# A change to a kernel

A Trainium2 kernel in raw Bass. Each change is traced through the code before it is run; then its result is given, and at the end why.

## The inputs

From the reference program:

~~~python
D_MODEL = 1024
BATCH = 1
SEQ = 2048
DEPTH = 1
HEAD_DIM = 64
MIX_WIDTH = D_MODEL
A_WIDTH = MIX_WIDTH // 4
A_HEADS = A_WIDTH // HEAD_DIM
CHUNK = 128
B_WIDTH = MIX_WIDTH // 2
B_HEADS = B_WIDTH // HEAD_DIM
B_KV_HEADS = B_HEADS // 4
KV_WIDTH = B_KV_HEADS * HEAD_DIM
WINDOW = 128
BLOCK = WINDOW
N_BUCKETS = 32
MAX_DISTANCE = 128
C_WIDTH = MIX_WIDTH - A_WIDTH - B_WIDTH
CONV_WIDTH = 31
IN_WIDTH = 2 * A_WIDTH + B_WIDTH + 2 * KV_WIDTH + 2 * C_WIDTH
N_EXPERTS = 32
N_GROUPS = 4
EXPERTS_PER_GROUP = N_EXPERTS // N_GROUPS
TOP_K = 2
D_EXPERT = D_MODEL // 2
MOE_BLOCK = 128
ALPHA = (2 * DEPTH) ** 0.25
BETA = (8 * DEPTH) ** -0.25
LN_EPS = 1e-5
ADA_SCALE = 0.2
NEG_INF = -1e30
kernel_name = 'hybrid_gmlp_swa_conformer_grouped_moe_encoder'
_drawn_inputs = setup_inputs
def setup_inputs(seed: int = 0) -> dict:
    key = jax.random.key(seed)
    ks = iter(jax.random.split(key, 40))
    def nrm(shape, s=1.0):
        return s * jax.random.normal(next(ks), shape, jnp.float32)
    L = DEPTH
    return {
        'x': nrm((BATCH, SEQ, D_MODEL)),
        'c': nrm((BATCH, D_MODEL)),
        'ada_w': nrm((L, D_MODEL, 6 * D_MODEL), ADA_SCALE * D_MODEL ** -0.5),
        'ada_b': nrm((L, 6 * D_MODEL), 0.02),
        'w_in': nrm((L, D_MODEL, IN_WIDTH), D_MODEL ** -0.5),
        'b_in': nrm((L, IN_WIDTH), 0.02),
        'gmlp_ln_g': 1.0 + nrm((L, A_WIDTH), 0.02),
        'gmlp_ln_b': nrm((L, A_WIDTH), 0.02),
        'gmlp_ws': nrm((L, A_HEADS, CHUNK, CHUNK), CHUNK ** -0.5),
        'gmlp_bs': 1.0 + nrm((L, A_HEADS, CHUNK), 0.02),
        'attn_sink': nrm((L, B_HEADS), 0.5),
        'conv_w': nrm((L, CONV_WIDTH, C_WIDTH), CONV_WIDTH ** -0.5),
        'conv_b': nrm((L, C_WIDTH), 0.02),
        'conv_ln_g': 1.0 + nrm((L, C_WIDTH), 0.02),
        'conv_ln_b': nrm((L, C_WIDTH), 0.02),
        'w_out': nrm((L, MIX_WIDTH, D_MODEL), BETA * MIX_WIDTH ** -0.5),
        'b_out': nrm((L, D_MODEL), 0.02),
        'ln_mix_g': 1.0 + nrm((L, D_MODEL), 0.02),
        'ln_mix_b': nrm((L, D_MODEL), 0.02),
        'w_gate': nrm((L, N_EXPERTS, D_MODEL, D_EXPERT), D_MODEL ** -0.5),
        'w_up': nrm((L, N_EXPERTS, D_MODEL, D_EXPERT), D_MODEL ** -0.5),
        'w_down': nrm((L, N_EXPERTS, D_EXPERT, D_MODEL), BETA * D_EXPERT ** -0.5),
        'ln_ffn_g': 1.0 + nrm((L, D_MODEL), 0.02),
        'ln_ffn_b': nrm((L, D_MODEL), 0.02),
        'rel_bias': nrm((N_BUCKETS, B_HEADS), 0.5),
        'router_w': nrm((D_MODEL, N_EXPERTS), D_MODEL ** -0.5),
        'router_bias': nrm((N_EXPERTS,), 0.01),
    }
def setup_inputs(seed=0):
    import zlib
    import numpy as np
    out = dict(_drawn_inputs(seed))
    spreads = {}
    factors = {'gmlp_ln_g': 3.631,
     'gmlp_ln_b': 4.599,
     'gmlp_bs': 3.406,
     'attn_sink': 8.0,
     'conv_ln_g': 3.731,
     'conv_ln_b': 6.593,
     'ln_ffn_g': 2.827,
     'ln_ffn_b': 2.91}
    for name, (base, spread) in spreads.items():
        noise = np.random.default_rng([zlib.crc32(name.encode()), seed]).standard_normal(out[name].shape)
        drawn = base * np.exp(spread * noise) if base else spread * noise
        out[name] = __import__('jax').numpy.asarray(drawn.astype(out[name].dtype))
    for name, factor in factors.items():
        out[name] = (out[name] * factor).astype(out[name].dtype)
    return out
~~~

## The kernel

This version passes the check below. Parts that the changes do not touch are left out, as marked.

~~~python
import math
from contextlib import ExitStack
import numpy as np
import concourse.bass as bass
from concourse import mybir
ALU = mybir.AluOpType
ACT = mybir.ActivationFunctionType
AX = mybir.AxisListType
F32 = mybir.dt.float32
F32R = mybir.dt.float32r
I32 = mybir.dt.int32
P = 128
D = 1024
SEQ = 2048
TILES = SEQ // P
DC = D // P
HD = 64
# ... lines 18 to 47 left out
PAD_TILES = 2
RING = 4
# ... lines 50 to 128 left out
    for sem, value in waits:
# ... lines 130 to 166 left out
def project_tokens(nc, io, keep):
    with ExitStack() as ctx:
        def sb(name, shape, dt=F32):
            return ctx.enter_context(nc.sbuf_tensor(name, shape, dt))
        def sem(name):
            keep["done_semaphores"].append(nc.alloc_semaphore(name=name))
            return keep["done_semaphores"][-1]
# ... lines 174 to 220 left out
        banks = [ctx.enter_context(nc.psum_tensor(f"proj_bank{b}", [P, HALF], F32)) for b in range(8)]
# ... lines 222 to 275 left out
        block = ctx.enter_context(nc.Block())
        @block.sync
        def _(sp):
# ... lines 279 to 341 left out
            for n in range(UNITS):
# ... lines 343 to 354 left out
                if h == 0 and r in (11, 19):
                    part = 0 if r == 11 else 1
                    sp.wait_ge(rows_ready, part + 1)
                    sp.dma_start(io["mods"][2 * part:2 * part + 2, :].rearrange("a (b n) -> (a b) n", n=HALF),
                                 mod_rows[0:P:32, part, :]).then_inc(rows_stored, 16)
# ... lines 360 to 396 left out
        def _(pe):
# ... lines 398 to 401 left out
            for c in range(2):
                for hh in range(2):
                    rows, head = slice(HD * hh, HD * hh + HD), 2 * c + hh
                    out = banks[5][rows, c * P:(c + 1) * P]
# ... lines 406 to 429 left out
            def sum_late(i):
                part, k = divmod(i, DC)
# ... lines 432 to 519 left out
        def _(dve):
            tt, ts, stt, copy = (nc.vector.tensor_tensor, nc.vector.tensor_scalar, nc.vector.scalar_tensor_tensor,
# ... lines 522 to 526 left out
            def low(out, raw, high):
                return tt(out, raw, high, ALU.subtract)
# ... lines 529 to 531 left out
            for k in range(DC):
# ... lines 533 to 535 left out
                for half in range(2):
# ... lines 537 to 539 left out
                    else:
                        last = stt(ada_sum[half], piece, ada_silu[:, k:k + 1], ada_sum[half], ALU.mult, ALU.add)
# ... lines 542 to 550 left out
            def split_w(h, p, side):
                c = chunk_of(h, p, side)
                dve.wait_ge(w_high, c + 1)
                if CHUNK_KINDS[p][side] == QUERY:
                    stt(w_lo[side][:, :, :], w_raw[side][:, :, :], MINUS_SCALE, w_hi[side][:, :, :].bitcast(F32),
                        ALU.mult, ALU.subtract).then_inc(w_low, 1)
# ... lines 557 to 578 left out
            def convolve(h):
                for c in range(CC):
                    for tap in range(TAPS):
# ... lines 582 to 588 left out
                        else:
                            dve.wait_ge(conv_steps, done)
                            stt(out, y_source(h, c, tap), cw[:, c, tap:tap + 1], out, ALU.mult, ALU.add
# ... lines 592 to 605 left out
            def finish_sgu(macro):
# ... lines 607 to 613 left out
                for i in range(4):
                    bank = banks[V_BANKS[i // 2]]
                    last = ts(v_nat[:, i, :], bank[:, (i % 2) * A_W:(i % 2 + 1) * A_W], v_mean[:, i, 0:1],
                              v_rstd[:, i:i + 1], ALU.subtract, ALU.mult)
                last.then_inc(v_norm_ready, 1)
            def gate_sgu(macro):
                dve.wait_ge(mix_filled, macro + 1)
                dve.wait_ge(act_emptied, units_up_to(PER_HALF * (macro // 2) + 13 + 2 * (macro % 2), EMPTIED_BY_ACT))
                for c in range(2):
                    stt(tmp[:, c, :].rearrange("p (t n) -> p t n", n=P),
# ... lines 624 to 634 left out
            def centre(h):
                for w in range(len(LN_WINDOWS[h])):
                    n, at = LN_WINDOWS[h][w][1], windows_before(h, w)
                    dve.wait_ge(mean_filled, at + 1)
                    tt(conv[:, :, conv_cols(h, w)], conv[:, :, conv_cols(h, w)],
                       banks[LN_BANKS[w]][:, 0:n].unsqueeze(1).to_broadcast([P, CC, n]), ALU.subtract
# ... lines 641 to 665 left out
            for h in range(2):
                taps = convolve(h)
                for r in range(PER_HALF):
# ... lines 669 to 676 left out
                    if kind == VALUE:
# ... lines 678 to 684 left out
                        stt(y_win[:, p, at:at + HALF], bank[:, :], bias, sig[:, m, :], ALU.add, ALU.mult
                            ).then_inc(dve_emptied, 1)
                    elif kind == KEY:
                        dve.wait_ge(kq_high, units_up_to(n, (KEY, QUERY)))
                        cols = slice(HALF * macro, HALF * (macro + 1))
                        stt(k_all[:, 1, cols], bank[:, :], bias, k_all[:, 0, cols].bitcast(F32), ALU.add,
                            ALU.subtract).then_inc(dve_emptied, 1)
                    elif kind == QUERY:
# ... lines 693 to 695 left out
                        stt(q_stage[:, slot, 1, :].bitcast(F32R), bank[:, :], bias, q_stage[:, slot, 0, :], ALU.add,
                            ALU.subtract).then_inc(dve_emptied, 1)
# ... lines 698 to 716 left out
                    if h == 0 and r in (9, 18):
                        part = 0 if r == 9 else 1
                        dve.wait_ge(late_used, DC * (part + 1))
                        tt(mod_rows[:, part, :], banks[ADA_BANK][:, :], ada_b_rows[:, part, :], ALU.add
                           ).then_inc(rows_read, 1)
                        dve.wait_ge(rows_read, part + 1)
                        rows = slice(0, P // 2) if part == 0 else slice(0, P)
                        ts(mod_rows[rows, part, :], mod_rows[rows, part, :], 1.0, None, ALU.add
# ... lines 725 to 926 left out
        def _(pool):
            ps = nc.gpsimd
            for macro in range(MACROS):
                pool.wait_ge(v_eps_ready, macro + 1)
                ps.tensor_tensor(v_rstd[:, :], v_var[:, :], C["minus_half"].to_broadcast([P, 4]), ALU.pow
# ... lines 932 to 952 left out
def attend_tokens(nc, io, keep):
    with ExitStack() as ctx:
        def sb(name, shape, dt=F32):
            return ctx.enter_context(nc.sbuf_tensor(name, shape, dt))
        def sem(name):
            return ctx.enter_context(nc.semaphore(name))
# ... lines 959 to 966 left out
        x1_gain, x1_shift = sb("x1_gain", [P, D]), sb("x1_shift", [P, D])
# ... lines 968 to 977 left out
        r, xn, h2, x1 = (sb(n, [P, D]) for n in ("r", "xn", "h2", "x1"))
# ... lines 979 to 983 left out
        r_stat = sb("r_stat", [P, 20])
# ... lines 985 to 1000 left out
        last_h2, last_x1 = spent[:, 0:D], spent[:, D:2 * D]
        taken = 2 * D
        def scratch(rows, width):
            nonlocal taken
            taken += width
            return spent[0:rows, taken - width:taken]
# ... lines 1007 to 1011 left out
        S = [ctx.enter_context(nc.psum_tensor(f"psum_scores{g}", [P, HALF], F32)) for g in range(2)]
        W = [ctx.enter_context(nc.psum_tensor(f"psum_wo{g}", [P, HALF], F32)) for g in range(2)]
        T = [ctx.enter_context(nc.psum_tensor(f"psum_pT{g}", [P, HALF], F32)) for g in range(2)]
        O = ctx.enter_context(nc.psum_tensor("psum_o", [P, HALF], F32))
        M = ctx.enter_context(nc.psum_tensor("psum_misc", [P, HALF], F32))
        N, B = S[0], [S[1], W[0], W[1]]
        band_landed, rows_landed, router_landed = keep["band_landed"], sem("rows_landed"), sem("router_landed")
        wo_landed = [sem(f"wo_kept_landed_{k}") for k in range(DC)]
        bias_landed, x_biased = sem("bias_landed"), sem("x_biased")
        setup_steps = sem("setup_steps")
        q_landed = keep["q_landed"]
        yac_landed = [sem(f"yac_landed_{i}") for i in range(2)]
        x_landed = [sem(f"x_tile_landed_{i}") for i in range(2)]
        scores_filled, scores_read, sink_arg_ready = (
            sem("scores_filled"), sem("scores_read"), sem("sink_arg_ready"))
        exp_ready, sink_exp_ready, p_inv_ready, probs_ready = (
# ... lines 1028 to 1040 stand in the diff
        spare_steps, spare_cleared = sem("spare_steps"), sem("spare_cleared")
        carry_ready, sc_read, h2_steps = sem("carry_ready"), sem("sc_read"), sem("h2_steps")
        den_steps, out_steps = sem("den_steps"), sem("out_steps")
        token_ready, ids_scattered, route_kept = sem("token_ready"), keep["ids_scattered"], sem("route_kept")
        half_h2_ready = sem("last_half_h2_ready")
# ... lines 1046 to 1051 stand in the diff
            return (s - lag) // 2 if 0 <= s - lag < TILES and (s - lag) % 2 == 0 else None
        STEPS = TILES + 7
        def blocks_of_tile(t):
            return range(max(t - 1, 0), min(t + 2, TILES))
        def band_cols(t):
            first = max(t - 1, 0) - (t - 1)
            return slice(P * first, P * (first + len(blocks_of_tile(t))))
        block = ctx.enter_context(nc.Block())
        @block.sync
        def _(sp):
# ... lines 1062 to 1066 left out
            def load_out(t):
                if t >= 2:
                    sp.wait_ge(wo_filled, 2 * (t - 1))
                    sp.wait_ge(r_ready, 2 * (t - 1))
# ... lines 1071 to 1098 left out
            sp.dma_start(x1_gain[:, :], io["ln_mix_g"]).then_inc(rows_landed, 16)
            sp.dma_start(x1_shift[:, :], io["ln_mix_b"]).then_inc(rows_landed, 16)
            sp.dma_start(h2_gain[:, :], io["mods"][2:3, :].to_broadcast([P, D])).then_inc(rows_landed, 16)
            sp.dma_start(h2_shift[:, :], io["mods"][1:2, :].to_broadcast([P, D])).then_inc(rows_landed, 16)
            for s in range(STEPS):
                if s >= 2 and tile_at(s, -1) is not None:
                    load_q(s + 1)
                if (t := tile_at(s, 1)) is not None and t > 1:
                    load_out(t)
                if (t := tile_at(s, 3)) is not None and t < LAST:
                    if t == LAST - 1:
# ... lines 1110 to 1126 stand in the diff
            mm, tr = nc.tensor.matmul, nc.tensor.transpose
            def transpose_probs(t, i):
                n = len(blocks_of_tile(t))
                pe.wait_ge(probs_ready, B_HEADS * t + 2 * i + 2)
                if i > 0 or t > 0:
                    pe.wait_ge(pT_ready, 2 * (QPAIRS * t + i))
                if i == 0 and t >= 3:
                    pe.wait_ge(h2T_ready, 2 * (t - 2))
                for g in range(KV_HEADS):
# ... lines 1136 to 1138 left out
            def scores(t, i):
# ... lines 1140 to 1145 left out
                for at, (ql, kl) in enumerate(((0, 0), (0, 1), (1, 0))):
                    for g in range(KV_HEADS):
                        rows = slice(HD * g, HD * g + HD)
                        last = mm(S[g][:, 0:n], q[rows, t % 2, i, ql, :], k_all[rows, kl, keys],
# ... lines 1150 to 1158 left out
            def project(t, i):
                if i == 1:
                    pe.wait_ge(yb_low, t + 1)
                if i == 0:
                    pe.wait_ge(yac_landed[t % 2], 32 * (t // 2 + 1))
                    if t > 0:
                        pe.wait_ge(r_ready, 2 * t)
                for k in (2 * i, 2 * i + 1):
                    if t == 0:
                        pe.wait_ge(wo_landed[k], 16)
                    for half in range(2):
# ... lines 1170 to 1174 left out
                        if k == DC - 1:
                            last.then_inc(wo_filled, 1)
            def weigh(t, chunks):
# ... lines 1178 to 1182 left out
                for c, b in list(enumerate(blocks_of_tile(t)))[chunks.start:chunks.stop]:
                    for g in range(KV_HEADS):
                        rows = slice(HD * g, HD * g + HD)
                        last = mm(O[rows, :], v_all[:, b, rows],
# ... lines 1187 to 1189 left out
            def transpose_h2(t):
                rows = last_h2 if t == LAST else h2[:, :]
                if t == LAST:
                    pe.wait_ge(half_h2_ready, 1)
                else:
                    pe.wait_ge(h2_ready, t + 1)
# ... lines 1196 to 1198 left out
                for part in range(2):
                    if t == LAST and part == 1:
                        pe.wait_ge(h2_ready, TILES)
                    for i in range(4):
                        k = 4 * part + i
                        last = tr(T[part][:, i * P:(i + 1) * P], rows[:, k * P:(k + 1) * P], ident)
# ... lines 1205 to 1220 left out
            def positions(u):
                pe.wait_ge(router_ready, u + 1)
                pe.wait_ge(sc_ready, TILES if u >= LAST_PAIR - 1 else 2 * u + 3)
# ... lines 1224 to 1231 left out
            for s in range(STEPS):
# ... lines 1233 to 1244 left out
                if (u := pair_at(s, 6)) is not None and u < LAST_PAIR - 1:
# ... lines 1246 to 1252 left out
            positions(LAST_PAIR - 1)
            positions(LAST_PAIR)
# ... lines 1255 to 1263 left out
            pe.wait_ge(r_ready, 2 * TILES)
# ... lines 1265 to 1270 left out
            for part, width in enumerate((P, after_p)):
                last = mm(B[2][0:1, part * P:part * P + width], of_block[:, 2, part:part + 1], ident[:, 0:width],
# ... lines 1273 to 1275 left out
        def _(dve):
            tt, ts, stt, copy = (nc.vector.tensor_tensor, nc.vector.tensor_scalar, nc.vector.scalar_tensor_tensor,
# ... lines 1278 to 1280 left out
            def low(out, raw, high):
                return tt(out, raw, high, ALU.subtract)
# ... lines 1283 to 1308 left out
            def add_bias(t):
# ... lines 1310 to 1312 left out
                stt(x_tile[:, t % 2, :], x_tile[:, t % 2, :], ALPHA, out_bias[:, :], ALU.mult, ALU.add
                    ).then_inc(x_biased, 1)
            def residual(t):
                out_n.begin(t)
                dve.wait_ge(x_biased, t + 1)
                if t > 0:
                    dve.wait_ge(xn_ready, t)
                for half in range(2):
                    cols = slice(half * HALF, (half + 1) * HALF)
                    dve.wait_ge(wo_filled, 2 * t + half + 1)
                    tt(r[:, cols], x_tile[:, t % 2, cols], W[half][:, :], ALU.add).then_inc(r_ready, 1)
                for half in range(2):
                    cols = slice(half * HALF, (half + 1) * HALF)
                    dve.wait_ge(r_ready, 2 * t + half + 1)
                    last = nc.vector.bn_stats(r_stat[:, 6 * half:6 * half + 6], r[:, cols])
                last.then_inc(out_steps, out_n.one())
                dve.wait_ge(out_steps, out_n.now())
                nc.vector.bn_aggr(r_stat[:, 12:14], r_stat[:, 0:12]).then_inc(out_steps, out_n.one())
                dve.wait_ge(out_steps, out_n.now())
                ts(r_stat[:, 14:15], r_stat[:, 13:14], LN_EPS, None, ALU.add).then_inc(eps_ready, 1)
# ... lines 1333 to 1337 left out
            def shift_mean(t):
                dve.wait_ge(rstd_ready, t + 1)
                stt(r_stat[:, 16:17], r_stat[:, 12:13], -1.0, r_stat[:, 15:16], ALU.mult, ALU.mult
                    ).then_inc(shift_ready, 1)
            def modulate(t):
                dve.wait_ge(xn_ready, t + 1)
                if t > 0:
                    dve.wait_ge(h2_stored, 16 * t)
                    dve.wait_ge(h2T_filled, 2 * t)
                tt(h2[:, :], xn[:, :], h2_gain[:, :], ALU.mult).then_inc(h2_steps, 1)
                dve.wait_ge(h2_steps, t + 1)
                tt(h2[:, :], h2[:, :], h2_shift[:, :], ALU.add).then_inc(h2_ready, 1)
            def keep_x1(t):
                if t > 0:
                    dve.wait_ge(x1_stored, 16 * t)
                else:
                    dve.wait_ge(spare_cleared, 32 * PAD_TILES + 32)
                    dve.wait_ge(setup_steps, 7)
                tt(x1[:, :], xn[:, :], x1_gain[:, :], ALU.mult).then_inc(x1_steps, 1)
                dve.wait_ge(x1_steps, t + 1)
                tt(x1[:, :], x1[:, :], x1_shift[:, :], ALU.add).then_inc(x1_ready, 1)
            def place(u):
                by_group = carry[:, :].rearrange("p (i g) -> p g i", g=GROUPS)
                pos_n.begin(u)
                dve.wait_ge(pos_filled, u + 1)
                dve.wait_ge(sc_ready, min(2 * u + 4, TILES))
                tt(at_place[:, :, :, :], M[:, P:P + 2 * E].rearrange("p (i e) -> p i e", i=2).unsqueeze(2
                   ).to_broadcast([P, 2, 2, E]), chosen[:, :, :, :], ALU.mult).then_inc(pos_read, 1)
                tt(by_group, by_group, mask[:, 0, :].rearrange("p (g i) -> p g i", g=GROUPS), ALU.add
                   ).then_inc(pos_steps, pos_n.one())
                dve.wait_ge(pos_read, u + 1)
                places = route[:, :, 0:6].rearrange("p i (a b) -> p i a b", b=3)[:, :, :, 1]
                experts = route[:, :, 0:6].rearrange("p i (a b) -> p i a b", b=3)[:, :, :, 0]
                nc.vector.tensor_reduce(places, at_place[:, :, :, :], AX.X, ALU.add).then_inc(pos_steps, pos_n.one())
                dve.wait_ge(pos_steps, pos_n.now())
                tt(by_group, by_group, mask[:, 1, :].rearrange("p (g i) -> p g i", g=GROUPS), ALU.add
                   ).then_inc(carry_ready, 1)
                n_starts = SLOTS - 1
                tt(starts[:, :, :, :], C["block_starts"].unsqueeze(1).unsqueeze(1).to_broadcast([P, 2, 2, n_starts]),
                   places.unsqueeze(3).to_broadcast([P, 2, 2, n_starts]), ALU.is_le).then_inc(pos_steps, pos_n.one())
                dve.wait_ge(pos_steps, pos_n.now())
                nc.vector.tensor_reduce(n_before[:, :, :], starts[:, :, :, :], AX.X, ALU.add
                                        ).then_inc(pos_steps, pos_n.one())
                stt(row[:, :, :], experts, float(ROWS), places, ALU.mult, ALU.add
                    ).then_inc(pos_steps, pos_n.one())
                dve.wait_ge(pos_steps, pos_n.now())
                if u >= 2:
                    dve.wait_ge(ids_scattered[u % 2], 64 * (u // 2))
                stt(addr[:, u % 2], n_before[:, :, :], float(ROWS * E - ROWS), row[:, :, :], ALU.mult, ALU.add
                    ).then_inc(addr_ready, 1)
                copy(entry[:, u % 2, :, :, 1].bitcast(F32), route[:, :, 0:6].rearrange("p i (a b) -> p i a b", b=3)[:, :, :, 2]
                     ).then_inc(route_kept, 1)
                pos_n.end()
# ... lines 1391 to 1483 left out
            def advance(parts, count):
                for _ in range(count):
                    next(parts, None)
            def modulate_last():
                dve.wait_ge(pT_filled, B_HEADS * TILES)
                stt(last_h2, r[:, :], r_stat[:, 12:13], h2_gain[:, :], ALU.subtract, ALU.mult).then_inc(h2_steps, 1)
                dve.wait_ge(rstd_ready, TILES)
                dve.wait_ge(h2_steps, TILES)
                for half, done in enumerate((half_h2_ready, h2_ready)):
# ... lines 1493 to 1503 stand in the diff
                def after():
                    dve.wait_ge(table_steps, made.now())
                dve.wait_ge(counted, 1)
                copy(counts, N[0:E, 0:1]).then_inc(table_steps, made.one())
                after()
                ts(over, C["block_starts"][0:E, :], counts[:, 0:1], None, ALU.is_lt).then_inc(table_steps, made.one())
                after()
                nc.vector.tensor_reduce(n_blocks, over, AX.X, ALU.add).then_inc(table_steps, made.one())
                after()
# ... lines 1513 to 1517 left out
                tt(blocks_of, block_end, first_block, ALU.subtract).then_inc(table_steps, made.one())
# ... lines 1519 to 1534 left out
                tt(n_passed, number, n_passed, ALU.subtract).then_inc(table_steps, made.one())
                tt(n_all, block_end[:, E - 1:E].to_broadcast([P, 2]), number, ALU.subtract).then_inc(table_steps, made.one())
                after()
                stt(started, n_passed, 0.5, live, ALU.is_lt, ALU.mult).then_inc(table_steps, made.one())
                stt(column, n_passed, float(E), expert, ALU.mult, ALU.add).then_inc(table_steps, made.one())
                after()
                stt(coming, gu_slot, 4.0, started, ALU.mult, ALU.add).then_inc(table_steps, made.one())
                stt(now, expert, 8.0, started, ALU.mult, ALU.add).then_inc(table_steps, made.one())
                stt(column, column, C["dead_column"], live, ALU.subtract, ALU.mult).then_inc(table_steps, made.one())
# ... lines 1544 to 1552 left out
            parts = iter(())
            for s in range(TILES + 1):
                z, attn, out, scaled = (tile_at(s, lag) for lag in (0, 1, 2, 3))
                if (u := pair_at(s, 5)) is not None:
                    advance(parts, 40)
                    parts = router(u)
                for i in range(QPAIRS):
                    if z is not None:
                        read_scores(z, i)
                    if i == 0 and (u := pair_at(s, 7)) is not None:
                        place(u)
# ... lines 1564 to 1567 left out
                    if i == 2 and scaled is not None:
                        keep_x1(scaled)
                    if i in (0, 3):
                        advance(parts, 4)
                if z is not None:
                    invert_sums(z)
                advance(parts, 2)
# ... lines 1575 to 1580 left out
                if s == 2:
                    dve.wait_ge(rows_landed, 64)
                    tt(h2[:, :], x1_shift[:, :], h2_gain[:, :], ALU.mult).then_inc(setup_steps, 1)
                    dve.wait_ge(setup_steps, 3)
                    tt(h2_shift[:, :], h2_shift[:, :], h2[:, :], ALU.add).then_inc(setup_steps, 1)
                    tt(h2_gain[:, :], h2_gain[:, :], x1_gain[:, :], ALU.mult).then_inc(setup_steps, 1)
                    dve.wait_ge(setup_steps, 5)
                    for norm_row in (x1_gain, x1_shift):
                        ts(norm_row[:, :], norm_row[:, :], ALPHA, None, ALU.mult).then_inc(setup_steps, 1)
# ... lines 1590 to 1600 stand in the diff
            place(LAST_PAIR - 1)
            advance(parts, 40)
# ... lines 1603 to 1609 stand in the diff
            af = nc.scalar.activation
            def keep_probs(t, i):
                n = len(blocks_of_tile(t))
                for g in range(KV_HEADS):
                    act.wait_ge(pT_filled, 2 * (QPAIRS * t + i) + g + 1)
                    if t > 0 and i == 0:
                        act.wait_ge(o_filled, t)
                    nc.scalar.copy(pT[:, g, 0:n, i, :], T[g][:, 0:n * P].rearrange("p (a b) -> p a b", b=P)
                                   ).then_inc(pT_ready, 1)
# ... lines 1619 to 1635 left out
            for s in range(STEPS):
# ... lines 1637 to 1646 left out
                if route_of is not None:
                    for part in range(2):
                        act.wait_ge(h2T_filled, 2 * route_of + part + 1)
                        if route_of > 0:
                            act.wait_ge(parts_filled, route_of)
                        nc.scalar.copy(h2T[:, 4 * part:4 * part + 4, :], T[part][:, :].rearrange(
# ... lines 1653 to 1660 left out
                if attn is not None:
                    act.wait_ge(o_filled, attn + 1)
                    if attn >= 2:
                        act.wait_ge(wo_filled, 2 * (attn - 1))
# ... lines 1665 to 1668 left out
                if out is not None and out < LAST:
                    act.wait_ge(shift_ready, out + 1)
                    if out > 0:
                        act.wait_ge(x1_steps, out)
                        act.wait_ge(h2_ready, out)
                    af(xn[:, :], r[:, :], ACT.Identity, bias=r_stat[:, 16:17], scale=r_stat[:, 15:16]
                       ).then_inc(xn_ready, 1)
# ... lines 1676 to 1685 left out
        def _(pool):
            ps = nc.gpsimd
            nc.clear_and_free_semaphores(keep["done_semaphores"])
            spare = x1[:, :].bitcast(I32)
            pool.wait_ge(wo_landed[DC - 1], 16)
            ps.memset(spare, 0).then_inc(spare_steps, 1)
            pool.wait_ge(spare_steps, 1)
            for t in range(TILES, TILES + PAD_TILES):
                pool.dma_start(io["x1"][t], x1[:, :]).then_inc(spare_cleared, 16)
                pool.dma_start(io["h2"][t], x1[:, :]).then_inc(spare_cleared, 16)
            pool.wait_ge(spare_cleared, 32 * PAD_TILES)
            ps.tensor_copy(spare.rearrange("p (n k a) -> p n k a", a=2, k=P)[:, :, :, 0],
                           C["pad_rows"].unsqueeze(1).to_broadcast([P, LIST_COLS * ROWS // P // P, P])
                           ).then_inc(spare_steps, 1)
            pool.wait_ge(spare_steps, 2)
            pool.dma_start(io["list_clear"], spare).then_inc(spare_cleared, 16)
            pool.wait_ge(spare_cleared, 32 * PAD_TILES + 16)
            ps.tensor_scalar(spare[0:1, 0:2 * P].rearrange("p (k a) -> p k a", a=2)[:, :, 0], C["pad_rows"][0:1, :],
                             float(QUARTERS * P), None, ALU.add).then_inc(spare_steps, 1)
# ... lines 1705 to 1720 stand in the diff
                        pool.wait_ge(xn_ready, out)
                    ps.tensor_tensor(r_stat[:, 15:16], r_stat[:, 14:15], C["minus_half"], ALU.pow
                                     ).then_inc(rstd_ready, 1)
                if (u := pair_at(s, 7)) is not None:
                    if u >= 2:
                        pool.wait_ge(ids_scattered[u % 2], 64 * (u // 2))
                    ps.tensor_copy(entry[:, u % 2, :, :, 0], C["token_rows"][:, 2 * u:2 * u + 2].unsqueeze(2
                                   ).to_broadcast([P, 2, 2])).then_inc(token_ready, 1)
                    pool.wait_ge(token_ready, u + 1)
# ... lines 1730 to 1737 left out
def expert_tiles(nc):
    with ExitStack() as ctx:
        def sb(name, shape, dt=F32):
            return ctx.enter_context(nc.sbuf_tensor(name, shape, dt))
# ... lines 1742 to 1749 left out
def run_experts(nc, io, keep):
    with ExitStack() as ctx:
        def sb(name, shape, dt=F32):
            return ctx.enter_context(nc.sbuf_tensor(name, shape, dt))
        def sem(name):
            return ctx.enter_context(nc.semaphore(name))
# ... lines 1756 to 1767 left out
        first_list, first_index = sb("first_list", [P, 2], I32), sb("first_index", [P, 1], I32)
# ... lines 1769 to 1776 left out
        GU, Y = (ctx.enter_context(nc.psum_tensor(f"psum_{n}", [P, HALF], F32)) for n in ("gate_up", "y"))
        L = [ctx.enter_context(nc.psum_tensor(f"psum_{n}", [P, HALF], F32)) for n in ("row_numbers", "row_weights")]
        first_list_landed = sem("first_list_landed")
# ... lines 1780 to 1786 left out
        sum_ready, mean_ready, squares_ready, var_ready, rstd_ready, centred, out_ready = (
            sem("sum_ready"), sem("mean_ready"), sem("squares_ready"), sem("var_ready"), sem("rstd_ready"),
# ... lines 1789 to 1794 left out
        x_gathered = [sem(f"x_gathered_{i}") for i in range(RING)]
# ... lines 1796 to 1805 left out
        def blocks(engine, but=0):
            return table_value(engine, N_ALL, but, BLOCKS_MIN - but, BLOCKS_MAX - but)
        def parts_of(word):
            next_first, first = word & 1, (word >> 1) & 1
            return next_first, first, word >> 4, ((word >> 2) & 3).with_bounds(min_val=0, max_val=GU_SLOTS - 1)
        def in_ring(tile, j):
            return tile[:, bass.ds(j % RING, 1), :].rearrange("p a b -> p (a b)")
        def quarter_of(tile, q):
            return tile[ROWS * q:ROWS * (q + 1)]
# ... lines 1815 to 1820 stand in the diff
            for scattered in ids_scattered:
                sp.wait_ge(scattered, 16 * TILES)
            for q in range(QUARTERS):
                sp.dma_start(quarter_of(first_list, q), io["list"][0:ROWS, :]).then_inc(first_list_landed, 16)
            def load_gate_up(e):
                for piece in range(DC // PIECE):
                    sp.wait_ge(gu_landed[piece], 16 * e)
                    if e > GU_SLOTS:
                        sp.wait_ge(gu_freed, e - GU_SLOTS + 1)
                    sp.dma_start(expert_piece(gu_raw[:, (e - 1) % GU_SLOTS], piece), io["w_gate_up"][DC // PIECE * e + piece]
                                 ).then_inc(gu_landed[piece], 16)
            def load_down(e):
                for piece in range(EC // PIECE):
                    sp.wait_ge(down_landed[piece], 16 * e)
                    if e > DOWN_SLOTS:
# ... lines 1836 to 1841 stand in the diff
                    [ROWS, QUARTER])).then_inc(gain2_landed, 16)
            for e in range(GU_SLOTS, E):
                load_gate_up(e)
                load_down(e - 1)
            load_down(E - 1)
            sp.wait_ge(down_freed, E)
            sp.dma_start(out_gain, io["ln_ffn_g"]).then_inc(out_rows_landed, 16)
            sp.dma_start(out_shift, io["ln_ffn_b"]).then_inc(out_rows_landed, 16)
            sp.wait_ge(gu_freed, E)
            sp.wait_ge(all_added, 1)
            for t in range(TILES):
                sp.dma_start(late(t), io["x1"][t]).then_inc(late_landed[t], 16)
# ... lines 1854 to 1858 left out
        def _(pool):
            ps = nc.gpsimd
            def number_of(index, j):
                return ps.tensor_copy(index[:, :], row_numbers[:, bass.ds(j, 1)])
            def gather(j, i):
# ... lines 1864 to 1871 left out
                pool.indirect_dma_start(x_rows[:, i, :], None, io["h2_rows"], bass.IndirectOffsetOnAxis(index, 0)
                                        ).then_inc(x_gathered[i], 16)
# ... lines 1874 to 1893 left out
                pool.wait_ge(scattered, 16 * TILES)
            for i, n in enumerate((P, NJ - P)):
                pool.indirect_dma_start(block_lists[i][0:n, :, :].rearrange("p a b -> p (a b)"), None, io["list_blocks"],
                                        bass.IndirectOffsetOnAxis(list_column[0:n, i:i + 1], 0)
                                        ).then_inc(lists_landed[i], 16)
            pool.wait_ge(first_quartered, 1)
            pool.indirect_dma_start(x_rows[:, 0, :], None, io["h2_rows"],
                                    bass.IndirectOffsetOnAxis(first_index[:, 0:1], 0)).then_inc(x_gathered[0], 16)
            last_round = (blocks(pool, but=RING) + (RING - 1)) // RING
# ... lines 1903 to 1908 stand in the diff
            round_of(last_round, with_next=False)
            for i in range(RING):
                wait_apart(pool, (numbers_ready, 1), (y_added[i], 16 * (last_round + 1)))
                wait_apart(pool, (numbers_ready, 1), (x_gathered[i], 16 * (last_round + 1)))
            for t in range(TILES):
                pool.wait_ge(var_ready, t + 1)
                ps.tensor_tensor(rstd[:, t:t + 1], var_eps[:, t:t + 1], C["minus_half"], ALU.pow
                                 ).then_inc(rstd_ready, 1)
        @block.tensor
# ... lines 1918 to 1960 left out
        def _(act):
# ... lines 1962 to 1977 left out
            def keep_x(j):
                for i in range(RING):
                    if not isinstance(j, int) or j >= i:
                        act.wait_ge(x_gathered[i], (j + (RING - i)) // RING * 16)
# ... lines 1982 to 2048 left out
        def _(dve):
            tt, ts, stt, copy = (nc.vector.tensor_tensor, nc.vector.tensor_scalar, nc.vector.scalar_tensor_tensor,
# ... lines 2051 to 2086 left out
            def weigh_rows(j):
                dve.wait_ge(down_chunk_done, EC * (j + 1))
                dve.wait_ge(y_room, j + 1)
                stt(in_ring(y_rows, j), Y[:, 0:QUARTER], weights[:, bass.ds(j, 1)], gain2[:, :],
# ... lines 2091 to 2095 left out
            def step(j):
# ... lines 2097 to 2100 left out
                hide(j)
                with dve.If(next_first > 0):
                    copy_gate_up(expert + 1, slot, j, GU_BY_DVE[2:])
                with dve.Else():
                    dve.sem_inc(gu_by_dve, len(GU_BY_DVE))
                if not isinstance(j, int) or j > 0:
                    with dve.If(first > 0):
                        copy_down(expert, expert & 1, j - 1)
                        free_down(expert)
# ... lines 2110 to 2117 stand in the diff
            dve.wait_ge(spread, 1)
            copy(weights[:, :], L[1][:, 0:NJ]).then_inc(weights_ready, 1)
            free_down(0)
            dve.wait_ge(weights_ready, 1)
            step(0)
            dve.wait_ge(gain2_landed, 16 * QUARTERS)
            n = blocks(dve)
            with dve.Fori(1, n) as j:
                step(j)
# ... lines 2127 to 2130 left out
            def centre(t):
                dve.wait_ge(squares_ready, t + 1)
                stt(late(t), late(t), minus_mean[:, t:t + 1], out_gain, ALU.add, ALU.mult
                    ).then_inc(centred, 1)
            def scale(t):
                dve.wait_ge(rstd_ready, t + 1)
                dve.wait_ge(centred, t + 1)
                stt(late(t), late(t), rstd[:, t:t + 1], out_shift, ALU.mult, ALU.add
# ... lines 2139 to 2144 left out
def build(nc, io):
    with ExitStack() as ctx:
        keep = {
            name: ctx.enter_context(nc.sbuf_tensor(name, shape, dt))
            for name, shape, dt in (("const", [P, CONST_W], F32), ("carry", [P, E], F32),
                                    ("table", [1, TABLE_ROWS, NJ], I32))
        }
        keep["done_semaphores"] = []
        keep["expert_tiles"] = expert_tiles(nc)
        keep["expert_width"] = EXPERT_WIDTH
        keep["gate_up_landed"] = [ctx.enter_context(nc.semaphore(f"gate_up_landed_{piece}"))
# ... lines 2156 to 2161 stand in the diff
            keep["v_all"] = mixing.enter_context(nc.sbuf_tensor("v_all", [P, TILES, KV_W], F32))
            keep["x_raw"] = mixing.enter_context(nc.sbuf_tensor("x_raw", [P, DC, HALF], F32))
            keep["q_tile"] = mixing.enter_context(nc.sbuf_tensor("q_tile", [P, 2, QPAIRS, 2, P], F32R))
            keep["band_landed"] = mixing.enter_context(nc.semaphore("band_landed"))
            keep["q_landed"] = [mixing.enter_context(nc.semaphore(f"q_landed_{i}")) for i in range(2)]
            project_tokens(nc, io, keep)
            attend_tokens(nc, io, keep)
        run_experts(nc, io, keep)
def kernel(**inputs):
# ... lines 2171 to 2174 left out
    def rows(v):
# ... lines 2176 to 2197 left out
    arrays = {
# ... lines 2199 to 2210 left out
        "g_shift": rows(a["gmlp_ln_b"]),
        "g_ws": a["gmlp_ws"][0].transpose(2, 0, 1),
        "g_bs": rows(a["gmlp_bs"]).reshape(P, A_HEADS, P),
        "sink": rows(a["attn_sink"]),
        "cw": conv.reshape(TAPS + 3, CC, P).transpose(2, 1, 0),
        "w_out": by_partition(a["w_out"][0][out_order]),
        "b_out": rows(a["b_out"]),
        "ln_mix_g": rows(a["ln_mix_g"]),
        "ln_mix_b": rows(a["ln_mix_b"]),
        "ln_ffn_g": rows(a["ln_ffn_g"]),
        "ln_ffn_b": rows(a["ln_ffn_b"]),
# ... lines 2222 to 2225 left out
        "rb": rows(a["router_bias"]),
# ... lines 2227 to 2230 left out
    io = {k: nc.dram_tensor(f"in_{k}", v.shape, mybir.dt.from_np(v.dtype), kind="ExternalInput").ap()
          for k, v in arrays.items()}
    io["out"] = nc.dram_tensor("out", (TILES, P, D), F32, kind="ExternalOutput").ap()
    io["toe"] = nc.dram_tensor("toe_rows", (B_HEADS, P, 4 * P), F32, kind="Internal")
    io["x1"] = nc.dram_tensor("x1_kept", (TILES + PAD_TILES, P, D), F32, kind="Internal").ap()
    io["h2"] = nc.dram_tensor("h2_kept", (TILES + PAD_TILES, P, D), F32, kind="Internal").ap()
# ... lines 2237 to 2243 left out
    io["x1_rows"] = io["x1"].rearrange("t p (q d) -> (t p q) d", q=QUARTERS)
# ... lines 2245 to 2252 left out
~~~

## The check

Each version is built for the chip and then run in the instruction-level simulator with its race detector on. The run must end, and the outputs must be finite and agree with the reference within bounds. A version can fail by a data race, a semaphore race, a deadlock, NaN or inf, wrong values, a read of memory that it has not written, or a refusal by the build. The simulator fills memory that was never written with NaN and refuses most reads of bytes that still belong to an earlier tile.

## Change 1, to the kernel above

~~~diff
--- before.py
+++ after.py
@@ -1028,13 +1028,14 @@
             sem("exp_ready"), sem("sink_exp_ready"), sem("p_inv_ready"), sem("probs_ready"))
         pT_filled, pT_ready, o_filled, yb_high, yb_low = (
             sem("pT_filled"), sem("pT_ready"), sem("o_filled"), sem("yb_high"), sem("yb_low"))
-        wo_filled, r_ready, eps_ready, rstd_ready, shift_ready, xn_ready, h2_ready, x1_ready = (
+        wo_filled, r_ready, eps_ready, rstd_ready, shift_ready, xn_ready, h2_ready = (
             sem("wo_filled"), sem("r_ready"), sem("eps_ready"), sem("rstd_ready"), sem("shift_ready"),
-            sem("xn_ready"), sem("h2_ready"), sem("x1_ready"))
+            sem("xn_ready"), sem("h2_ready"))
         h2T_filled, h2T_ready, logits_filled, sc_ready = (
             sem("h2T_filled"), sem("h2T_ready"), sem("logits_filled"), sem("sc_ready"))
         parts_filled, parts_ready = sem("logit_parts_filled"), sem("logit_parts_ready")
-        x1_steps, x1_stored, h2_stored = sem("x1_steps"), sem("x1_stored"), sem("h2_stored")
+        h2_stored = sem("h2_stored")
+        x1_ready, x1_steps, x1_stored = keep["x1_ready"], keep["x1_steps"], keep["x1_stored"]
         router_steps, router_ready, pos_filled, pos_read, pos_steps, addr_ready = (
             sem("router_steps"), sem("router_ready"), sem("pos_filled"), sem("pos_read"), sem("pos_steps"),
             sem("addr_ready"))
@@ -1046,6 +1047,8 @@
         counted, table_steps, table_ready = sem("counted"), sem("table_steps"), sem("table_ready")
         n_blocks_ready, of_block_ready, column_ready = sem("n_blocks_ready"), sem("of_block_ready"), sem("column_ready")
         LAST, LAST_PAIR = TILES - 1, TILES // 2 - 1
+        keep["last_rows"] = {"xn": xn, "x1": x1, "r": r, "r_stat": r_stat, "gain": x1_gain, "shift": x1_shift,
+                             "last_x1": last_x1}
         def tile_at(s, lag):
             return s - lag if 0 <= s - lag < TILES else None
         def pair_at(s, lag):
@@ -1110,17 +1113,15 @@
                         load_first(0, experts["gate_up_now"], "w_gate_up", "gate_up_landed", DC // PIECE)
                     sp.wait_ge(h2_ready, t + 1)
                     sp.dma_start(io["h2"][t], h2[:, :]).then_inc(h2_stored, 16)
-                    sp.wait_ge(x1_ready, t + 1)
-                    sp.dma_start(io["x1"][t], x1[:, :]).then_inc(x1_stored, 16)
+                    if t < LAST - 1:
+                        sp.wait_ge(x1_ready, t + 1)
+                        sp.dma_start(io["x1"][t], x1[:, :]).then_inc(x1_stored, 16)
             load_first(0, experts["down_now"], "w_down", "down_landed", EC // PIECE)
             sp.wait_ge(h2_ready, TILES)
             sp.dma_start(io["h2"][LAST], last_h2).then_inc(h2_stored, 16)
             sp.wait_ge(wo_filled, 2 * TILES)
             for e in (1, 2):
                 load_first(e, experts["gate_up_raw"][:, e - 1], "w_gate_up", "gate_up_landed", DC // PIECE)
-            sp.wait_ge(x1_ready, TILES)
-            sp.dma_start(io["x1"][LAST], last_x1).then_inc(x1_stored, 16)
-            sp.wait_ge(x1_stored, 16 * TILES)
             sp.wait_ge(h2_stored, 16 * TILES)
         @block.tensor
         def _(pe):
@@ -1493,11 +1494,6 @@
                     cols = slice(half * HALF, (half + 1) * HALF)
                     stt(last_h2[:, cols], last_h2[:, cols], r_stat[:, 15:16], h2_shift[:, cols], ALU.mult, ALU.add
                         ).then_inc(done, 1)
-            def keep_last_x1():
-                dve.wait_ge(x1_ready, LAST)
-                stt(last_x1, r[:, :], r_stat[:, 12:13], x1_gain[:, :], ALU.subtract, ALU.mult).then_inc(x1_steps, 1)
-                dve.wait_ge(x1_steps, TILES)
-                stt(last_x1, last_x1, r_stat[:, 15:16], x1_shift[:, :], ALU.mult, ALU.add).then_inc(x1_ready, 1)
             def block_table():
                 made = Count()
                 made.begin(0)
@@ -1590,11 +1586,11 @@
                 advance(parts, 2 if pair_at(s, 5) is not None else 40)
             modulate(LAST - 1)
             add_bias(LAST)
-            place(LAST_PAIR - 2)
             parts = router(LAST_PAIR - 1)
-            advance(parts, 4)
+            advance(parts, 8)
             residual(LAST)
             modulate_last()
+            place(LAST_PAIR - 2)
             advance(parts, 40)
             parts = router(LAST_PAIR)
             advance(parts, 15)
@@ -1603,7 +1599,6 @@
             place(LAST_PAIR)
             block_table()
             keep_words()
-            keep_last_x1()
             dve.wait_ge(route_kept, TILES // 2)
         @block.scalar
         def _(act):
@@ -1705,16 +1700,8 @@
             pool.wait_ge(spare_steps, 3)
             pool.dma_start(io["list_dead"], spare[0:1, 0:2 * P]).then_inc(spare_cleared, 16)
             pool.wait_ge(spare_cleared, 32 * PAD_TILES + 32)
-            def keep_x1(t):
-                pool.wait_ge(xn_ready, t + 1)
-                pool.wait_ge(x1_stored, 16 * t)
-                ps.tensor_tensor(x1[:, :], xn[:, :], x1_gain[:, :], ALU.mult).then_inc(x1_steps, 1)
-                pool.wait_ge(x1_steps, t + 1)
-                ps.tensor_tensor(x1[:, :], x1[:, :], x1_shift[:, :], ALU.add).then_inc(x1_ready, 1)
             for s in range(STEPS):
                 out = tile_at(s, 2)
-                if out == LAST:
-                    keep_x1(LAST - 1)
                 if out is not None:
                     pool.wait_ge(eps_ready, out + 1)
                     if 0 < out < LAST:
@@ -1815,6 +1802,8 @@
         def late(t):
             return gu_raw[:, t // DC, t % DC, :]
         out_gain, out_shift = down_raw[:, 0, 0, :], down_raw[:, 0, 1, :]
+        late_rows = keep["last_rows"]
+        x1_ready, x1_steps, x1_stored = keep["x1_ready"], keep["x1_steps"], keep["x1_stored"]
         block = ctx.enter_context(nc.Block())
         @block.sync
         def _(sp):
@@ -1836,6 +1825,10 @@
                         sp.wait_ge(down_freed, e - DOWN_SLOTS + 1)
                     sp.dma_start(expert_piece(down_raw[:, e % DOWN_SLOTS], piece), io["w_down"][EC // PIECE * e + piece]
                                  ).then_inc(down_landed[piece], 16)
+            for t, rows in ((TILES - 2, late_rows["x1"][:, :]), (TILES - 1, late_rows["last_x1"])):
+                sp.wait_ge(x1_ready, t + 1)
+                sp.dma_start(io["x1"][t], rows).then_inc(x1_stored, 16)
+            sp.wait_ge(x_gathered[0], 16)
             load_down(1)
             for q in range(QUARTERS):
                 sp.dma_start(quarter_of(gain2, q), io["mods"][3:4, q * QUARTER:(q + 1) * QUARTER].to_broadcast(
@@ -1903,6 +1896,7 @@
             pool.wait_ge(numbers_ready, 1)
             for i in range(1, RING):
                 gather(i, i)
+            pool.wait_ge(x1_stored, 16 * TILES)
             round_of(0)
             with pool.Fori(1, last_round) as turn:
                 round_of(turn)
@@ -2110,8 +2104,21 @@
                 turn_hidden(j)
                 if not isinstance(j, int) or j > 0:
                     weigh_rows(j - 1)
+            def keep_late_x1():
+                gain, shift, r_stat = late_rows["gain"], late_rows["shift"], late_rows["r_stat"]
+                x1, last_x1 = late_rows["x1"], late_rows["last_x1"]
+                dve.wait_ge(x1_stored, 16 * (TILES - 2))
+                tt(x1[:, :], late_rows["xn"][:, :], gain[:, :], ALU.mult).then_inc(x1_steps, 1)
+                dve.wait_ge(x1_steps, TILES - 1)
+                tt(x1[:, :], x1[:, :], shift[:, :], ALU.add).then_inc(x1_ready, 1)
+                stt(last_x1, late_rows["r"][:, :], r_stat[:, 12:13], gain[:, :], ALU.subtract, ALU.mult
+                    ).then_inc(x1_steps, 1)
+                dve.wait_ge(x1_steps, TILES)
+                dve.wait_ge(x1_ready, TILES - 1)
+                stt(last_x1, last_x1, r_stat[:, 15:16], shift[:, :], ALU.mult, ALU.add).then_inc(x1_ready, 1)
             dve.sem_inc(gu_by_dve, len(GU_BY_DVE))
             dve.sem_inc(down_by_dve, len(DOWN_BY_DVE))
+            keep_late_x1()
             take_apart(0)
             take_apart(1)
             turn_x(0)
@@ -2156,6 +2163,8 @@
                                   for piece in range(DC // PIECE)]
         keep["down_landed"] = [ctx.enter_context(nc.semaphore(f"down_landed_{piece}"))
                                for piece in range(EC // PIECE)]
+        for name in ("x1_ready", "x1_steps", "x1_stored"):
+            keep[name] = ctx.enter_context(nc.semaphore(name))
         keep["ids_scattered"] = [ctx.enter_context(nc.semaphore(f"ids_scattered_{i}")) for i in range(2)]
         with ExitStack() as mixing:
             keep["k_all"] = mixing.enter_context(nc.sbuf_tensor("k_all", [P, 2, SEQ], F32R))
~~~

### Trace

1. The diff, in order.
   - `x1_ready`, `x1_steps` and `x1_stored` move from `attend_tokens` to `keep`.
   - `keep["last_rows"]` stores handles to `xn`, `x1`, `r`, `r_stat`, `x1_gain`, `x1_shift` and `last_x1`.
   - Sync in the attention block stores x1 only for t < 14. It drops the tile 15 store and the wait `x1_stored, 16 * TILES`.
   - Vector loses `keep_last_x1`. `place(5)` moves behind `modulate_last()`, and the router advance grows from 4 to 8.
   - Pool loses `keep_x1(14)`.
   - `run_experts` gains two stores on Sync, a Sync wait on `x_gathered[0]`, a Pool wait on `x1_stored`, and `keep_late_x1` on Vector.
   - `build` allocates the three semaphores.

2. Counts of `x1_steps`. In the Vector loop s runs 0..16 with `scaled = tile_at(s, 3)`, so `keep_x1` runs for tiles 0..13 and leaves `x1_steps` = 14 and `x1_ready` = 14. The late block then gives 15 after the multiply (wait `TILES - 1` = 15), `x1_ready` 15 after the add, and `x1_steps` 16 after the `stt` (wait `TILES`). The last `stt` brings `x1_ready` to 16. ScalarE waits `x1_steps, out` for out ≤ 14, and 14 is reached. Every total matches.

3. Counts of `x1_stored`. Attention stores tiles 0..13, giving 224, and Vector waits `16 * (TILES - 2)` = 224. The stores of 14 and 15 come after `x1_ready` 15 and 16, both later than that wait, so they cannot fill it. Pool waits for 256 before `round_of(0)`, which puts both rows in DRAM before any round. The Trainium skill says only the full count of DMA increments means the data landed, and 256 is the full count.

4. Does moving `place(5)` lose `mask` or `chosen`? `router(6)` now runs eight steps before it. The passing tail runs fifteen steps of `router(7)` before `place(6)`, and neither line is altered. The router body is the same generator for each u, so its first fifteen steps are compatible with a pending place of the pair before. Eight fall inside fifteen.

5. Can the move deadlock? `residual(15)` needs `wo_filled` 32, and `modulate_last` needs `pT_filled` 128 and `rstd_ready` 16. Pool at s = 17 takes out = 15 first and only then pair 5, so `rstd_ready` 16 does not hang on `addr_ready` 6. On TensorE, `positions(5)` is at s = 16 and wants `router_ready` 6, which `router(5)` delivers when the loop advances it. Logits of tiles 12 and 13 could already complete without `pos_read` 6, because `place(5)` itself waits `sc_ready` 14. The order inside the TensorE loop is left out, but the printed lags show no cycle.

6. Can Sync hang in `run_experts`? It loads `first_list`, then waits `x1_ready` 15 and 16, which Vector gives at its start after needing only 224 on `x1_stored`. `x_gathered[0]` 16 comes from Pool's first gather, behind `first_quartered`. Nothing printed there needs `load_down(1)`. That closes.

7. Values. `xn` holds tile 14, because ScalarE writes it only for out < LAST. `r` and `r_stat[:, 12]`, `[:, 15]` belong to tile 15. `x1_gain` and `x1_shift` carry the ALPHA scaling. (r − mean) · gain · rstd + shift is the removed formula. All operands are SBUF fp32, so engine legality is fine.

8. Who owns the bytes now? `xn, x1, r, r_stat, x1_gain, x1_shift` come from `sb(...)`, that is `ctx.enter_context(nc.sbuf_tensor(...))`, and `attend_tokens` leaves that stack before `run_experts(nc, io, keep)`. `last_x1` is `spent[:, D:2 * D]`. The line defining `spent` is left out, but `modulate_last` waits for all `pT_filled` before writing it, so it aliases attention-phase memory. The mixing stack is closed too. No hunk reserves any of these bytes in `run_experts`.

9. What does `run_experts` place there? Sizes per partition: `late(t)` indexes `gu_raw` in [DC, D] fp32 slots of 32 KiB. Expert 3 is the first gate-up load there, as `range(GU_SLOTS, E)` with experts 1 and 2 preloaded suggests, so three slots are 96 KiB. `down_raw` has slots of 4·4 KiB = 16 KiB, with two probable from `expert & 1`, so 32 KiB. The current gate-up and down copies add 48 KiB if fp32. That is about 176 KiB, before rows, lists, weights and const.

10. By the end of attention, experts 0, 1 and 2 already occupy about 112 KiB. The mixing tensors take 16 + 8 + 16 + 8 = 48 KiB. `r, xn, h2, x1` and the four gain and shift rows take another 32 KiB. These rows likely lie over what later becomes gate-up slot 2, `down_raw` or the small tensors of `run_experts`. The exact offsets are left out, so the overlap is inferred.

11. Are the reuses ordered? In the old version the end of the attention block had `sp.wait_ge(x1_stored, 16 * TILES)`, so all these bytes were dead.
    `sp.dma_start(io["x1"][t], rows).then_inc(x1_stored, 16)`
    `sp.wait_ge(x_gathered[0], 16)`
    `load_down(1)`
    The gather semaphore says nothing about the two stores. The skill states that DMAs on one queue are not ordered at completion, and that only the completion semaphore is an order. `load_down(1)` and later `load_gate_up(3)` wait only on their own landed counts. If `x1` or `last_x1` lies under their slots, the load writes bytes that the store may still read.

12. The small tensors fare no better under overlap. `first_list`, `block_lists` and `x_rows[:, 0]` are filled by DMAs from Sync and Pool with no wait on `x1_ready`, while Vector is still reading `xn`, `r` and the gains. Vector could equally write `last_x1` over a landed list. ScalarE and TensorE start as well. The only protection would be a layout with no shared byte, and no printed line gives one.

13. Weighing. Semaphore counts, the moved `place`, deadlock and arithmetic all close. The open place is the use of SBUF after its stack is closed. The space estimate makes overlap more likely than not. The expected first failure is a data race between the late x1 rows and a load or tensor of `run_experts`. A lucky layout would let it pass.

Verdict before the run: it fails with a data race (chance of passing: 39 in 100).

### Result

The version failed with a data race.

~~~text
RaceCondition: Single-core race (core 0)
READ(xn) without proper synchronization with prior op WRITE(first_list) that updates first_list_landed to 16, but this READ only waited on first_list_landed >= 0 since its last clear or decrement (80 increments before that are not counted). The prior op is SDMA packets on HWDGE queue of SP (qSPDynamicHW) engines 0,1,2,3,4,5,6,7,8,9,10,11,12,13,14,15 (#264 on engine 0).
Prior Instruction I-8793 :  SP DMACopy wait:S[ids_scattered_1]>=256 out=[dt.int32@first_list_set:[[2, 32], [1, 2]]] in=[dt.int32@expert_lists_set:[[2, 32], [1, 2]]] queue=qSPDynamicHW mode=Copy oob_is_err=True cce_op=AluOpType.bypass single_packet=False ant_dge_precooked=True  update:S[first_list_landed]+=16
Current Instruction I-10635 : DVE TensorTensor wait:S[x1_stored]>=224 out=[dt.float32@x1_set:[[1024, 128], [1, 1024]]] in=[dt.float32@xn_set:[[1024, 128], [1, 1024]], dt.float32@x1_gain_set:[[1024, 128], [1, 1024]]] op=AluOpType.mult  update:S[x1_steps]++1
~~~

## Why change 1 failed

Another version passed the same check. Against the failing version (the hunks that bear on the fault; 3 others are left out):

~~~diff
--- before.py
+++ after.py
@@ -1047,8 +1047,6 @@
         counted, table_steps, table_ready = sem("counted"), sem("table_steps"), sem("table_ready")
         n_blocks_ready, of_block_ready, column_ready = sem("n_blocks_ready"), sem("of_block_ready"), sem("column_ready")
         LAST, LAST_PAIR = TILES - 1, TILES // 2 - 1
-        keep["last_rows"] = {"xn": xn, "x1": x1, "r": r, "r_stat": r_stat, "gain": x1_gain, "shift": x1_shift,
-                             "last_x1": last_x1}
         def tile_at(s, lag):
             return s - lag if 0 <= s - lag < TILES else None
         def pair_at(s, lag):
@@ -1113,15 +1111,16 @@
                         load_first(0, experts["gate_up_now"], "w_gate_up", "gate_up_landed", DC // PIECE)
                     sp.wait_ge(h2_ready, t + 1)
                     sp.dma_start(io["h2"][t], h2[:, :]).then_inc(h2_stored, 16)
-                    if t < LAST - 1:
-                        sp.wait_ge(x1_ready, t + 1)
-                        sp.dma_start(io["x1"][t], x1[:, :]).then_inc(x1_stored, 16)
+                    sp.wait_ge(x1_ready, t + 1)
+                    sp.dma_start(io["x1"][t], x1[:, :]).then_inc(x1_stored, 16)
             load_first(0, experts["down_now"], "w_down", "down_landed", EC // PIECE)
             sp.wait_ge(h2_ready, TILES)
             sp.dma_start(io["h2"][LAST], last_h2).then_inc(h2_stored, 16)
             sp.wait_ge(wo_filled, 2 * TILES)
             for e in (1, 2):
                 load_first(e, experts["gate_up_raw"][:, e - 1], "w_gate_up", "gate_up_landed", DC // PIECE)
+            sp.wait_ge(x1_ready, TILES)
+            sp.dma_start(io["x1"][LAST], last_x1).then_inc(x1_stored, 16)
             sp.wait_ge(h2_stored, 16 * TILES)
         @block.tensor
         def _(pe):
@@ -1494,6 +1493,12 @@
                     cols = slice(half * HALF, (half + 1) * HALF)
                     stt(last_h2[:, cols], last_h2[:, cols], r_stat[:, 15:16], h2_shift[:, cols], ALU.mult, ALU.add
                         ).then_inc(done, 1)
+            def keep_last_x1(part):
+                if part == 0:
+                    stt(last_x1, r[:, :], r_stat[:, 12:13], x1_gain[:, :], ALU.subtract, ALU.mult).then_inc(x1_steps, 1)
+                else:
+                    dve.wait_ge(x1_steps, TILES)
+                    stt(last_x1, last_x1, r_stat[:, 15:16], x1_shift[:, :], ALU.mult, ALU.add).then_inc(x1_ready, 1)
             def block_table():
                 made = Count()
                 made.begin(0)
@@ -1586,11 +1591,12 @@
                 advance(parts, 2 if pair_at(s, 5) is not None else 40)
             modulate(LAST - 1)
             add_bias(LAST)
+            keep_x1(LAST - 1)
+            place(LAST_PAIR - 2)
             parts = router(LAST_PAIR - 1)
-            advance(parts, 8)
+            advance(parts, 1)
             residual(LAST)
             modulate_last()
-            place(LAST_PAIR - 2)
             advance(parts, 40)
             parts = router(LAST_PAIR)
             advance(parts, 15)
@@ -1599,6 +1605,8 @@
             place(LAST_PAIR)
             block_table()
             keep_words()
+            keep_last_x1(0)
+            keep_last_x1(1)
             dve.wait_ge(route_kept, TILES // 2)
         @block.scalar
         def _(act):
@@ -1802,8 +1810,6 @@
         def late(t):
             return gu_raw[:, t // DC, t % DC, :]
         out_gain, out_shift = down_raw[:, 0, 0, :], down_raw[:, 0, 1, :]
-        late_rows = keep["last_rows"]
-        x1_ready, x1_steps, x1_stored = keep["x1_ready"], keep["x1_steps"], keep["x1_stored"]
         block = ctx.enter_context(nc.Block())
         @block.sync
         def _(sp):
@@ -1825,9 +1831,6 @@
                         sp.wait_ge(down_freed, e - DOWN_SLOTS + 1)
                     sp.dma_start(expert_piece(down_raw[:, e % DOWN_SLOTS], piece), io["w_down"][EC // PIECE * e + piece]
                                  ).then_inc(down_landed[piece], 16)
-            for t, rows in ((TILES - 2, late_rows["x1"][:, :]), (TILES - 1, late_rows["last_x1"])):
-                sp.wait_ge(x1_ready, t + 1)
-                sp.dma_start(io["x1"][t], rows).then_inc(x1_stored, 16)
             sp.wait_ge(x_gathered[0], 16)
             load_down(1)
             for q in range(QUARTERS):
@@ -2104,21 +2107,8 @@
                 turn_hidden(j)
                 if not isinstance(j, int) or j > 0:
                     weigh_rows(j - 1)
-            def keep_late_x1():
-                gain, shift, r_stat = late_rows["gain"], late_rows["shift"], late_rows["r_stat"]
-                x1, last_x1 = late_rows["x1"], late_rows["last_x1"]
-                dve.wait_ge(x1_stored, 16 * (TILES - 2))
-                tt(x1[:, :], late_rows["xn"][:, :], gain[:, :], ALU.mult).then_inc(x1_steps, 1)
-                dve.wait_ge(x1_steps, TILES - 1)
-                tt(x1[:, :], x1[:, :], shift[:, :], ALU.add).then_inc(x1_ready, 1)
-                stt(last_x1, late_rows["r"][:, :], r_stat[:, 12:13], gain[:, :], ALU.subtract, ALU.mult
-                    ).then_inc(x1_steps, 1)
-                dve.wait_ge(x1_steps, TILES)
-                dve.wait_ge(x1_ready, TILES - 1)
-                stt(last_x1, last_x1, r_stat[:, 15:16], shift[:, :], ALU.mult, ALU.add).then_inc(x1_ready, 1)
             dve.sem_inc(gu_by_dve, len(GU_BY_DVE))
             dve.sem_inc(down_by_dve, len(DOWN_BY_DVE))
-            keep_late_x1()
             take_apart(0)
             take_apart(1)
             turn_x(0)
~~~

`keep["last_rows"]` hands out tensors such as `xn`, which `attend_tokens` allocated through `ctx.enter_context`. That stack is closed before `run_experts` allocates `first_list`, and the message shows the two sharing SBUF bytes.

In the new block Sync waits only for `ids_scattered`, then issues `sp.dma_start(quarter_of(first_list, q), ...)`. Vector runs `tt(x1[:, :], late_rows["xn"][:, :], gain[:, :], ALU.mult)` after waiting for `x1_stored` >= 16 × 14 = 224. It has waited for 0 on `first_list_landed`, and the list load waits for nothing that follows Vector's read. So the load may put list words in `xn` before the multiply reads it.

The deciding rule is in the code and message: bytes freed by a closed stack belong to the next allocation, and the DMA that fills them has to be ordered with Vector's read, which nothing here does. The repair drops `last_rows` and `keep_late_x1`. It computes tile 14 with `keep_x1(LAST - 1)` and tile 15 with `keep_last_x1(0)` and `(1)` inside the attention block, and issues both stores there. That cures the reported read.

A chip could be harmed too: the Trainium skill says engines and DMA are ordered only by semaphores, so x1 could be wrong (not run).

The trace in hindsight. Steps 8 and 12 decided it: the stack closes first, then `first_list` is filled with no wait on Vector's reads of `xn`. Step 10's layout was inferred; the message confirms an overlap only for `xn` with `first_list`. The sizes in step 9 and the ownership of `spent` in step 8 rested partly on left-out lines.

Step 11 named a second hazard, the stores of tiles 14 and 15 against `load_down(1)`. The passing version still issues both stores with no printed Sync wait for 256 before that load. The failing version's Pool waits for 256, but the passing version's form of that wait is not printed, since the local name `x1_stored` is gone from `run_experts` and three hunks are left out. Its pass shows no fault there in the simulator, for a reason that the printed lines do not settle, and says nothing about a chip. The values behind step 4's eight router steps before `place(5)` stay untested, since the run stopped before the comparison and the passing version places first.

To carry over. When work moves past the end of the stack that allocated its tensors, check each old tensor it still reads or writes against the new phase's allocations and first DMA loads, and look for a semaphore in both directions.
